# A change to a kernel

A Trainium2 kernel in Tile. Each change is traced through the code before it is run; then its result is given, and at the end why.

## The inputs

From the reference program:

~~~python
D_MODEL = 1024
BATCH = 1
SEQ = 256
DEPTH = 2
M_HEADS = 4
M_QK_DIM = 128
M_V_DIM = 256
M_QK_WIDTH = M_HEADS * M_QK_DIM
M_V_WIDTH = M_HEADS * M_V_DIM
M_CHUNK = 64
CONV_K = 4
A_Q_HEADS = 16
A_KV_HEADS = 4
A_HEAD_DIM = 64
A_GROUP = A_Q_HEADS // A_KV_HEADS
A_Q_WIDTH = A_Q_HEADS * A_HEAD_DIM
A_KV_WIDTH = A_KV_HEADS * A_HEAD_DIM
WINDOW = 128
N_BUCKETS = 32
MAX_DISTANCE = 128
D_FF = 4 * D_MODEL
EPS = 1e-6
IN_SIZES = (2 * M_QK_WIDTH, M_V_WIDTH, M_V_WIDTH, M_HEADS, M_HEADS,
            A_Q_WIDTH, A_KV_WIDTH, A_KV_WIDTH, D_MODEL, D_MODEL)
N_IN = sum(IN_SIZES)
DEPTH_2 = 1
HEAD_DIM = 64
N_HEADS_MOBA = 8
N_HEADS_SB = 8
W_MOBA = N_HEADS_MOBA * HEAD_DIM
W_SB = N_HEADS_SB * HEAD_DIM
MOBA_BLOCK = 256
MOBA_TOPK = 3
Q_CHUNK = 128
PEER_HEADS = 8
PEER_NKEYS = 128
PEER_N_EXPERTS = PEER_NKEYS * PEER_NKEYS
PEER_QDIM = 256
PEER_HALF = PEER_QDIM // 2
PEER_TOPK = 16
PEER_TOK_CHUNK = 128
RMS_EPS = 1e-6
IN_WIDTH = sum(IN_SPLITS)
_drawn_inputs = setup_inputs
def setup_inputs(seed=0):
    out = dict(first_inputs(seed))
    for name, value in second_inputs(seed + 1).items():
        if name != "x":
            out[name + "_2"] = value
    return out
def setup_inputs(seed=0):
    import zlib
    import numpy as np
    out = dict(_drawn_inputs(seed))
    spreads = {}
    factors = {'conv_b': 3.53,
     'b_igate': 64.0,
     'attn_sinks': 3.911,
     'norm1_g_2': 3.935,
     'norm2_g_2': 17.102,
     'final_norm_g_2': 27.971}
    for name, (base, spread) in spreads.items():
        noise = np.random.default_rng([zlib.crc32(name.encode()), seed]).standard_normal(out[name].shape)
        drawn = base * np.exp(spread * noise) if base else spread * noise
        out[name] = __import__('jax').numpy.asarray(drawn.astype(out[name].dtype))
    for name, factor in factors.items():
        out[name] = (out[name] * factor).astype(out[name].dtype)
    return out
~~~

## The kernel

This version passes the check below. Parts that the changes do not touch are left out, as marked.

~~~python
import math
from collections import deque
import numpy as np
import concourse.bass as bass
import concourse.tile as tile
from concourse import mybir
F32 = mybir.dt.float32
F32R = mybir.dt.float32r
F16 = mybir.dt.float16
U32 = mybir.dt.uint32
AF = mybir.ActivationFunctionType
OP = mybir.AluOpType
PSUM = bass.MemoryType.PSUM
D = 1024
T = 256
KT = 8
EPS = 1e-6
NEG = -1e30
BW = 15
PR = (1.25, 1.65, 1.6, 1.5)
PZ = 2
GI = 3
LOOK, LAG, HI, LO, RAW = 4, 1, 6, 5, 3
FIRST, PIECE = 4, 512
NC = 32
NS, NA, NX, NB = 52, 60, 84, 96
KB = 0.61
GS = 2.0 ** 15
PK_G = 0
PK_CW = 56
PK_CB = PK_CW + 64
PK_BG = PK_CB + 16
PK_SK = PK_BG + 4
PK_WG = PK_SK + 32
PK_N = PK_WG + 320
C_ID = 0
C_IO = 128
C_TRI = 256
C_CM = 384
C_ZM = 640
C_OH = 1024
C_ON = 1408
C_N = 1792
Q_HEADS = [(j, 4 + j) if j < 4 else (4 + j, 8 + j) for j in range(8)]
# ... lines 45 to 95 left out
def lay_out(inp):
# ... lines 97 to 101 left out
    def tk(w, j):
        k = w.shape[0] // 128
        n = 16 // k
        b = w[:, j * n * 128:(j + 1) * n * 128].reshape(k, 128, n, 128)
        return b.transpose(1, 2, 0, 3).reshape(128, 2048)
    def mk(w, c0, nc, k0):
        nk = 2048 // nc
        b = w[k0 * 128:(k0 + nk) * 128, c0:c0 + nc].reshape(nk, 128, nc)
        return b.transpose(1, 0, 2).reshape(128, 2048)
    order = plan()
    wst = np.empty((len(order), 128, 2048), np.float32)
    waq = [f["w_in"][l][:, offs["aq"] + aqcols] for l in range(2)]
    wba = [f["w_branch_a"][l][aqcols] for l in range(2)]
# ... lines 115 to 152 left out
    def colv(a):
        return a.reshape(-1, 128).T
# ... lines 155 to 202 left out
class Weights:
    def __init__(self, nc, pool, wst, order):
        self.nc, self.pool, self.wst, self.order = nc, pool, wst, order
        self.raw, self.his, self.halves = {}, {}, {}
        self.loaded = self.split = self.done = self.used = 0
    def load(self):
        if self.loaded < len(self.order):
            t = self.pool.tile([128, 2048], F32, name="raw", tag="raw", bufs=RAW)
            n = 1024 if self.loaded < FIRST else 2048
            for o in range(0, 2048, n):
                self.nc.sync.dma_start(t[:, o:o + n], self.wst[self.loaded][:, o:o + n])
            self.raw[self.loaded] = t
            self.loaded += 1
    def load_first(self, between):
        t = self.pool.tile([128, 2048], F32, name="raw", tag="raw", bufs=RAW)
        self.nc.sync.dma_start(t[:, :1024], self.wst[0][:, :1024])
        between()
        self.nc.sync.dma_start(t[:, 1024:], self.wst[0][:, 1024:])
        self.raw[0] = t
        self.loaded = 1
    def pieces(self, i):
        n = 1024 if i >= FIRST else PIECE
        return [slice(j, j + n) for j in range(0, 1024, n)]
    def first(self):
        p, h = divmod(self.split, 2)
        while self.loaded <= p:
            self.load()
        hi = self.pool.tile([128, 1024], F32R, name="whi", tag="whi", bufs=HI)
        for s in self.pieces(self.split):
            self.nc.scalar.copy(hi[:, s], self.raw[p][:, h * 1024:(h + 1) * 1024][:, s])
        self.his[self.split] = hi
        self.split += 1
    def second(self):
        p, h = divmod(self.done, 2)
        hi = self.his.pop(self.done)
        lo = self.pool.tile([128, 1024], F32R, name="wlo", tag="wlo", bufs=LO)
        for s in self.pieces(self.done):
            self.nc.vector.tensor_sub(lo[:, s], self.raw[p][:, h * 1024:(h + 1) * 1024][:, s], hi[:, s].bitcast(F32))
        self.halves[self.done] = (hi, lo)
        self.done += 1
        if h == 1:
            del self.raw[p]
            self.load()
    def pump(self, upto):
        n = 2 * len(self.order)
        while self.split < min(upto, n) or self.done < min(upto - LAG, n):
            if self.split < min(upto, n) and self.split <= self.done + LAG:
                self.first()
            else:
                self.second()
    def get(self, nm):
        assert self.order[self.used // 2][0] == nm, (self.order[self.used // 2], nm)
        self.pump(self.used + 1 + LOOK)
        r = self.halves.pop(self.used)
        self.used += 1
        return r
    def get_all(self, nm, n):
        self.pump(self.used + 2 + LOOK)
        r = [self.halves.pop(self.used + i) for i in range(n)]
        self.used += n
        assert self.order[(self.used - 1) // 2][0] == nm
        return r
def body(tc, wst, xt, pk_d, cst_d, alibi_d, mg_d, fg_d, sk_d, rb_d, out):
    nc = tc.nc
    with tc.tile_pool(name="main", bufs=1) as sp, tc.tile_pool(name="wk", bufs=1) as wk, \
            tc.tile_pool(name="ws", bufs=1) as wp, tc.tile_pool(name="ps", bufs=1, space=PSUM) as ps, \
            tc.tile_pool(name="dr", bufs=1, space=bass.MemoryType.DRAM) as dr, tc.manual_schedule():
        pools = {}
        def slot(tag, dt=F32, n=2048):
            return pools["at"].tile([128, n], dt, name=tag, tag=tag)
        ws = Weights(nc, wp, wst, plan())
        mm, act, dve = nc.tensor.matmul, nc.scalar.activation, nc.vector
        def bank(tag, n):
            return ps.tile([128, 512], F32, name=tag, tag=tag, bufs=n)
        def mmb():
            return bank("mm", 3)
        def acb():
            return bank("ac", 4)
        def sdb():
            return bank("sd", 1)
        def v3(t, a, b, off=0):
            return t[:, off:off + a * b].rearrange("p (a b) -> p a b", a=a)
        def cat(o, n):
            return pools["cst"][:, o - 256:o - 256 + n]
        def r8(tag):
            return v3(slot(tag, F32R), 8, T)
        XR = sp.tile([128, NB - NX, T], F32, name="X")
        X = XR[:, :8]
        nc.scalar.preload_act_table_set("exp_and_others")
        ws.load_first(lambda: [nc.sync.dma_start(X[:, 2 * j:2 * j + 2], v3(xt, 2, T, off=512 * j)) for j in range(4)])
        pk = wk.tile([128, PK_N], F32, name="pk")
        nc.scalar.dma_start(pk[:, :PK_CW], pk_d[:, :PK_CW])
        cst = wk.tile([128, 256], F32, name="cst")
# ... lines 296 to 301 left out
        ones = wk.tile([128, 256], F32, name="ones")
# ... lines 303 to 306 left out
        mhalf = wk.tile([128, 2], F32, name="mhalf")
        dve.memset(mhalf, -0.5)
        lanes = [deque(), deque(), deque()]
        clock = [0, 0.0, 1.0, 0.0, 1.0]
        pending = []
        def advance(lane):
            while lane:
                try:
                    next(lane[0])
                    return
                except StopIteration:
                    lane.popleft()
        def tick():
            clock[1] += clock[2]
            while clock[1] >= 1:
                clock[1] -= 1
                clock[0] ^= 1
                advance(lanes[clock[0]])
            clock[3] += clock[4]
            while clock[3] >= 1:
                clock[3] -= 1
                advance(lanes[2])
        def weave(gens, budget):
            gens, left = deque(gens), budget
            while gens:
                g = gens.popleft()
                try:
                    left -= next(g)
                except StopIteration:
                    continue
                gens.append(g)
                if left <= 0:
                    left += budget
                    yield
        def table_act(t, func):
            act(t, t, func)
            clock[1] -= PZ
        def idle(n):
            for _ in range(n):
                yield
        def start(gens, rate):
            clock[2] = rate
            for i, g in enumerate(gens):
                lanes[i % 2].append(g)
            return gens
        def finish(gens):
            while any(g.gi_frame is not None for g in gens):
                for lane in lanes:
                    advance(lane)
        def drain(which=(0, 1, 2)):
            while any(lanes[i] for i in which):
                for i in which:
                    advance(lanes[i])
        def flush(n=99):
            while pending and n:
                pending.pop(0)()
                n -= 1
        def three(out_ap, hi, lo, ah, al, first, last):
            mm(out_ap, hi, ah, start=first, stop=False, skip_group_check=True)
            mm(out_ap, hi, al, start=False, stop=False, skip_group_check=True)
            mm(out_ap, lo, ah, start=False, stop=last, skip_group_check=True)
        def prod_t(nm, act_parts, done, n, nk=KT, outer=(), k2=False, mid=None, keep=False, more=False):
            if k2:
                ah, al = [{k: t[:, k // 2, k % 2] for k in range(nk)} for t in act_parts]
            else:
                ah, al = [{k: t[:, k] for k in range(nk)} for t in act_parts]
            def step(p, b, w, k, o):
                s = slice(o * 128, o * 128 + 128)
                three(p[:, b * T:b * T + T], w[0][:, s], w[1][:, s], ah[k], al[k], k == 0 and b == 0, k == nk - 1)
            def first(k):
                if k % 2:
                    flush(1)
            for j in range(n):
                p = acb() if (mid or more) and j > 1 - more else mmb()
                if nk == KT and j in outer:
                    w = ws.get_all(nm, 2)
                    for k in range(nk):
                        for b in range(2):
                            step(p, b, w[b], k, k)
                        first(k)
                        if k % 2 and k < 7:
                            tick()
                elif nk == KT:
                    for b in range(2):
                        w = ws.get(nm)
                        for k in range(nk):
                            step(p, b, w, k, k)
                            first(k)
                            if k == 3 or (k == 7 and b == 0):
                                tick()
                else:
                    w = ws.get(nm)
                    for b in range(2):
                        for k in range(nk):
                            step(p, b, w, k, b * nk + k)
                            first(k)
                        if b == 0:
                            tick()
                if j == 0 and mid:
                    nop = [lambda: None]
                    pending.extend(nop * mid[2] + [mid[0]] + nop * mid[3] + [mid[1]])
                pending.append(lambda j=j, p=p: done(j, p))
                tick()
            if not keep:
                flush()
        def prod_m(nm, act_parts, done, n, nc_):
            ah, al = act_parts
            kh = 1024 // nc_
            for j in range(n):
                p = [mmb(), mmb()]
                for h in range(KT // kh):
                    hi, lo = ws.get(nm)
                    for t in range(2):
                        o = p[t][:, :nc_]
                        for kk in range(kh):
                            k = h * kh + kk
                            s = slice(kk * nc_, (kk + 1) * nc_)
                            a, b = ah[:, k, t * 128:t * 128 + 128], al[:, k, t * 128:t * 128 + 128]
                            mm(o, a, hi[:, s], start=k == 0, stop=False)
                            mm(o, a, lo[:, s], start=False, stop=False)
                            mm(o, b, hi[:, s], start=False, stop=k == KT - 1)
                        if h == 0 and t == 0:
                            flush()
                        if h < KT // kh - 1 or t == 0:
                            tick()
                pending.append(lambda j=j, p=p: done(j, p))
                tick()
            flush()
        def parts(hi, lo, src):
            nc.scalar.copy(hi, src)
            dve.tensor_sub(lo, src, hi.bitcast(F32))
        def b2(t):
            return t[:, None, :].to_broadcast([128, 2, T])
        H = [sp.tile([128, 8, T], F32R, name=n) for n in ("Hh", "Hl")]
        acc = XR[:, 8:10].rearrange("p a b -> p (a b)")
        Rb, Rb8 = XR[:, 10], XR[:, 11]
        rt = wk.tile([128, 2], F32, name="rt")
        gff = wk.tile([128, 8], F32, name="gff")
        def exp_ln():
            nc.scalar.preload_act_table_set("natural_log_exp_and_others")
        def gain(i):
            return pk[:, PK_G + 8 * i:PK_G + 8 * i + 8]
        def sum_sq(a, g=None):
            sq = None
            for j in range(4):
                new = wk.tile([128, 512], F32, name="sq", bufs=2) if j else a
                if g is None:
                    act(v3(new, 2, T), X[:, 2 * j:2 * j + 2], AF.Square)
                else:
# ... lines 456 to 465 left out
        def norm_pair(j, g):
            for k in (2 * j, 2 * j + 1):
                act(H[0][:, k], X[:, k], AF.Identity, scale=g[:, k:k + 1])
            for k in (2 * j, 2 * j + 1):
                dve.scalar_tensor_tensor(H[1][:, k], X[:, k], g[:, k:k + 1], H[0][:, k].bitcast(F32),
                                         op0=OP.mult, op1=OP.subtract)
        sums = []
        def norm_sums(*later, now=True, ahead=LOOK):
            if ahead is not None:
                ws.pump(ws.used + 2 + ahead)
            later = list(later)
            if now:
                for _ in sum_sq(acc):
                    pass
            else:
                later[:0] = [(acc, None)]
            sums[:] = [sum_sq(a, g) for a, g in later]
            lanes[2].extend(sums)
        def token_sums(*accs):
            p = sdb()
            for i, a in enumerate(accs):
                for t in range(2):
                    mm(p[:, 2 * i + t:2 * i + t + 1], a[:, t * 128:t * 128 + 128], ones[:, :1], start=True, stop=True,
                       skip_group_check=True)
            return p
        def over_tokens(p, o, r):
            for t in range(2):
                mm(p[:, o + t * 128:o + t * 128 + 128], r[:, t:t + 1].to_broadcast([128, 128]), ident, start=True,
                   stop=True, skip_group_check=True)
        def rsqrt(a):
            nc.gpsimd.tensor_tensor(a, a, mhalf[:, :a.shape[1]], op=OP.pow)
        def rsqrt_mean(out, sums, n=D):
            dve.tensor_scalar(out, sums, 1.0 / n, EPS, op0=OP.mult, op1=OP.add)
            rsqrt(out)
        def mean_a():
            finish(sums)
            rsqrt_mean(rt, token_sums(acc)[:, :2])
        def mean_b():
            p = sdb()
            over_tokens(p, 0, rt)
            dve.tensor_copy(Rb, p[:, :T])
            act(Rb8, p[:, :T], AF.Copy, scale=0.125)
        mean_r = (mean_a, mean_b, 6, 3)
        mean_0 = (mean_a, mean_b, 9, 4)
        def mean_r2(acc2):
            r1 = wk.tile([128, 4], F32, name="r1")
            def a():
                finish(sums)
                p = token_sums(acc, acc2)
                rsqrt_mean(r1[:, :2], p[:, :2])
                dve.tensor_tensor(rt, p[:, 2:4], r1[:, :2], op=OP.mult)
                dve.tensor_tensor(rt, rt, r1[:, :2], op=OP.mult)
                rsqrt_mean(rt, rt)
                dve.tensor_mul(rt, rt, r1[:, :2])
            def b():
# ... lines 521 to 525 left out
                r1b = pools["at"].tile([128, T], F32, name="r1b", tag="junk")
                dve.tensor_copy(r1b, p[:, T:])
                def rest():
                    for k in range(KT):
                        dve.scalar_tensor_tensor(X[:, k], X[:, k], gain(6)[:, k:k + 1], r1b, op0=OP.mult, op1=OP.mult)
                        if k % 2:
                            yield
                lanes[2].append(rest())
            return a, b, 11, 5
        BT = []
        def bias_load():
            BT.extend(v3(slot(f"BT{i}"), 8, T) for i in range(2))
            rb = wk.tile([32, 16], F32, name="rb")
            nc.sync.dma_start(rb, rb_d)
            oh, row = [pools["at"].tile([128, 768], F32, name="oh", tag="L", bufs=2) for _ in range(2)]
            nc.sync.dma_start(oh, cst_d[:, C_OH:])
            return rb, oh, row[:16, :384]
        def bias_table(rb, oh, row):
# ... lines 544 to 548 left out
            d = dr.tile([16, n, 384], F32, name="toep")
            nc.gpsimd.dma_start(d, row[:, None, :].to_broadcast([16, n, 384]))
            for i in range(2):
                for a in range(0, 128, n):
                    src = bass.AP(tensor=d.tensor, offset=d.offset + 8 * i * n * 384 + 127 - a,
                                  ap=[[383, n], [n * 384, 8], [1, 256]])
                    nc.gpsimd.dma_start(BT[i][a:a + n], src)
            yield
        OW = ((0, 128), (128, 256))
        def scores(j, Q, K, kblk, stick):
            p = [acb(), acb()]
            rows = [slice(64 * e, 64 * e + 64) for e in range(2)]
            if stick:
                for e, r in enumerate(rows):
                    mm(p[e][:, :T], K[r, kblk, :128], Q[r, j], start=True, stop=True)
                for e, r in enumerate(rows):
                    mm(p[e][:, T:384], K[r, kblk, 128:], Q[r, j, 128:], start=True, stop=True, skip_group_check=True)
            else:
                for e, r in enumerate(rows):
                    mm(p[e][:, :128], Q[r, j, :128], K[r, kblk, :128], start=True, stop=True)
                for e, r in enumerate(rows):
                    mm(p[e][:, 128:384], Q[r, j, 128:], K[r, kblk], start=True, stop=True, skip_group_check=True)
            return p
        def values(j, P, V, vcol, Y):
            p = acb()
            rows = [slice(64 * e, 64 * e + 64) for e in range(2)]
            cols = [slice(vcol + 64 * e, vcol + 64 * e + 64) for e in range(2)]
            for e in range(2):
                mm(p[rows[e], :T], V[:, 0, cols[e]], P[:, e, :T], start=True, stop=False, skip_group_check=True)
            for e in range(2):
                mm(p[rows[e], 128:T], V[:, 1, cols[e]], P[:, e, T:], start=False, stop=True, skip_group_check=True)
            yield
            nc.scalar.copy(Y[0][:, j], p[:, :T])
            yield
            dve.tensor_sub(Y[1][:, j], p[:, :T], Y[0][:, j].bitcast(F32))
            yield
        def soft_pair(j, Q, K, V, kblk, bias, sink, Y):
            at = pools["at"]
            sm = at.tile([128, 5, 2, 2], F32, name="sm", bufs=2)
            p = scores(j, Q, K, kblk, False)
            yield
            L = at.tile([128, 2, 384], F32, name="L", bufs=2)
            for e in range(2):
                for b, (o, w) in enumerate(OW):
                    dve.tensor_tensor_reduce(L[:, e, o:o + w], p[e][:, o:o + w], bias(e)[:, 256 - w:], 1.0,
                                             NEG if sink is None else sink[:, e:e + 1], op0=OP.add, op1=OP.max,
                                             accum_out=sm[:, 0, e, b:b + 1])
            dve.tensor_scalar_mul(sm[:, 1], sm[:, 0], -1.0)
            yield
            for e in range(2):
                for b, (o, w) in enumerate(OW):
                    act(L[:, e, o:o + w], L[:, e, o:o + w], AF.Exp, bias=sm[:, 1, e, b:b + 1],
                        accum_out=sm[:, 2, e, b:b + 1])
                if sink is not None:
                    act(sm[:, 3, e], sm[:, 1, e], AF.Exp, bias=sink[:, e:e + 1])
                yield
            if sink is not None:
                dve.tensor_add(sm[:, 2], sm[:, 2], sm[:, 3])
            dve.reciprocal(sm[:, 4], sm[:, 2])
            for b, (o, w) in enumerate(OW):
                l = L[:, :, o:o + w]
                dve.tensor_tensor(l, l, sm[:, 4, :, b:b + 1].to_broadcast([128, 2, w]), op=OP.mult)
            yield
            p = [acb(), acb()]
            for e in range(2):
                for i in range(3):
                    nc.tensor.transpose(p[e][:, i * 128:i * 128 + 128], L[:, e, i * 128:i * 128 + 128], ident)
            yield
            for e in range(2):
                nc.scalar.copy(L[:, e], p[e][:, :384])
            yield
            yield from values(j, L, V, 128 * kblk, Y)
        def stick_pair(j, Q, K, V, s, sums, Y):
            p = scores(j, Q, K, j, True)
            yield
            z = pools["at"].tile([128, 2, 384], F32, name="L", bufs=2)
            for e in range(2):
                dve.tensor_tensor(z[:, e], p[e][:, :384], cat(C_ZM, 384), op=OP.add)
            dve.scalar_tensor_tensor(s, z, -1.0, z, op0=OP.mult, op1=OP.min)
            yield
            act(s, s, AF.Exp)
            act(s, s, AF.Ln, bias=1.0)
            yield
            dve.scalar_tensor_tensor(s, z, 0.0, s, op0=OP.max, op1=OP.add)
            yield
            tri, one, hl = sums
            nc.scalar.copy(hl[:, 0], s)
            yield
            dve.tensor_sub(hl[:, 1], s, hl[:, 0].bitcast(F32))
            yield
            pa, pb = [acb()[:, :2 * n].rearrange("p (e t) -> p e t", e=2) for n in (T, 128)]
            for i in range(2):
                mm(pa, tri, hl[:, i, :, :T], start=i == 0, stop=False, skip_group_check=True)
            for i in range(2):
                mm(pa[:, :, 128:], one, hl[:, i, :, T:], start=False, stop=i == 1, skip_group_check=True)
            for i in range(2):
                mm(pb, tri, hl[:, i, :, T:], start=i == 0, stop=i == 1, skip_group_check=True)
            yield
            dve.tensor_tensor(z[:, :, :T], z[:, :, :T], pa, op=OP.subtract)
            dve.tensor_tensor(z[:, :, T:], z[:, :, T:], pb, op=OP.subtract)
            yield
            act(z, z, AF.Exp)
            yield
            yield from values(j, z, V, 128 * j, Y)
        def mixer(l):
            CV, MQt, MV, MOt = slot("CV", n=8 * 259), slot("MQ"), slot("MV", n=8 * 257), slot("MO")
            MQ, MO = v3(MQt, 8, T), v3(MOt, 2, 1024)
            AQ, KV = v3(slot("AQ"), 8, T), slot("KV")
            GBt = slot("GB")
            GB = v3(GBt, 8, T)
            HA = (r8("HA"), r8("HB"))
            AK, AV = v3(KV, 2, T), v3(KV, 2, 256, off=512)
            MV4 = MV[:, :2 * 4 * 257].rearrange("p (t h c) -> p t h c", t=2, h=4)
            CVx = CV[:, :8 * 259].rearrange("p (a b) -> p a b", a=8)
            mgb = KV[:, 1024:2048]
            (nc.gpsimd if l else nc.sync).dma_start(mgb, bass.AP(tensor=mg_d.tensor, offset=mg_d.offset + l * D,
                                             ap=[[0, 128], [1, D]]))
            wg = [pools["at"].tile([128, 160], F32R, name=n, tag="hm", bufs=2) for n in ("wgh", "wgl")]
            def ev_scaled(dst, r):
                def f(j, p):
                    dve.tensor_tensor(dst[:, 2 * j:2 * j + 2], v3(p, 2, T), b2(r), op=OP.mult)
                return f
            if l == 0:
                lanes[2].append(bias_table(*bias))
            prod_t("aq", H, ev_scaled(AQ, Rb8), 4, outer=(0,) if l else (), mid=mean_r if l else mean_0)
            parts(wg[0], wg[1], pk[:, PK_WG + 160 * l:PK_WG + 160 * l + 160])
            prod_t("ak", H, ev_scaled(AK, Rb), 1)
            def ev_av(j, p):
                for t in range(2):
                    act(AV[:, t], p[t][:, :256], AF.Copy, scale=rt[:, t:t + 1])
            prod_m("av", H, ev_av, 1, 256)
            G = acc[:4].rearrange("p (a b) -> p a b", a=2)
# ... lines 681 to 689 left out
            acol = wk.tile([128, 2, 4], F32, name="acol")
            expm = wk.tile([128, 2, 4], F32, name="expm")
            nM = pools["at"].tile([4, T], F32, name="nM")
            nMd = dr.tile([4, T], F32, name="nMd", bufs=2)
            def gates():
                ig, F = G[:, 0], G[:, 1]
                ww = pools["at"].tile([128, 2, T], F32, name="ww", tag="hm", bufs=2)
# ... lines 697 to 714 left out
                yield
                p = sdb()
                for t in range(2):
                    s = slice(t * 128, t * 128 + 128)
                    nc.tensor.transpose(p[:, 4 * t:4 * t + 4], ig[:, s], ident[:4, :4])
                    nc.tensor.transpose(p[:, 8 + 4 * t:12 + 4 * t], w2[:, s], ident[:4, :4])
                dve.tensor_copy(acol, v3(p, 2, 4))
                act(expm, v3(p, 2, 4, off=8), AF.Exp)
                dve.scalar_tensor_tensor(expm, expm, EPS, expm, op0=OP.mult, op1=OP.mult)
                yield
            c = PK_SK + 16 * l
            exp_ln()
            swa = start([soft_pair(j, AQ, AK, AV, j // 4, lambda e, j=j: BT[j // 4][:, 2 * (j % 4) + e],
                                   pk[:, c + 2 * j:c + 2 * j + 2], HA) for j in range(8)], PR[0])
            dve.memset(CVx[:, :, :3], 0.0)
            def ev_mqk(j, p):
                dve.tensor_tensor(CVx[:, 2 * j:2 * j + 2, 3:], v3(p, 2, T), b2(Rb), op=OP.mult)
            def conv():
                for c in range(8):
                    w = pk[:, PK_CW + 32 * l + 4 * c:PK_CW + 32 * l + 4 * c + 4]
                    bcol = pk[:, PK_CB + 8 * l + c:PK_CB + 8 * l + c + 1]
                    act(MQ[:, c], CVx[:, c, 0:T], AF.Identity, scale=w[:, 0:1], bias=bcol)
                    for i in range(1, 4):
                        dve.scalar_tensor_tensor(MQ[:, c], CVx[:, c, i:i + T], w[:, i:i + 1], MQ[:, c],
                                                 op0=OP.mult, op1=OP.add)
# ... lines 740 to 744 left out
                yield
            lanes[2].append(gates())
            prod_t("mqk", H, ev_mqk, 4)
            lanes[2].append(conv())
            dve.memset(MV4[:, :, :, 256:257], 1.0)
            def ev_mv(j, p):
                for t in range(2):
                    act(MV4[:, t, 2 * j:2 * j + 2, :256], v3(p[t], 2, 256), AF.Copy, scale=rt[:, t:t + 1])
            prod_m("mv", H, ev_mv, 2, 512)
            def ev_mo(j, p):
                for t in range(2):
                    act(MO[:, t, 512 * j:512 * j + 512], p[t], AF.Copy, scale=rt[:, t:t + 1])
            prod_m("mo", H, ev_mo, 2, 512)
            table_act(MOt, AF.Sigmoid)
            exp_ln()
            HM = []
            def gated():
                for t in range(2):
                    dve.tensor_mul(MO[:, t], MO[:, t], mgb)
                    yield
                nc.gpsimd.dma_start(mgb, bass.AP(tensor=nMd.tensor, offset=nMd.offset, ap=[[0, 128], [1, 4 * T]]))
                yield from idle(GI)
                HM.extend(slot(tag, F32R).rearrange("p (h e t) -> p h e t", h=4, e=2) for tag in ("CV", "AQ"))
                start([mlstm(h) for h in range(4)], PR[3])
                yield
            def mlstm(h):
                kq, nm = acb(), mgb[:, h * T:h * T + T]
                q, k = MQ[:, h], MQ[:, 4 + h]
                mm(kq[:, :T], k[:, :128], q, start=True, stop=True)
                mm(kq[:, T:384], k[:, 128:], q[:, 128:], start=True, stop=True, skip_group_check=True)
                yield
                W = pools["at"].tile([128, 2, 384], F32, name="L", bufs=2)[:, 0]
                cm = cat(C_CM, T)
                dve.scalar_tensor_tensor(W[:, :T], nm, acol[:, 0, h:h + 1], cm, op0=OP.add, op1=OP.add)
                dve.scalar_tensor_tensor(W[:, T:384], nm[:, 128:T], acol[:, 1, h:h + 1], cm[:, :128],
                                         op0=OP.add, op1=OP.add)
                yield
                act(W, W, AF.Exp)
                yield
                dve.scalar_tensor_tensor(W, kq[:, :384], 128 ** -0.5, W, op0=OP.mult, op1=OP.mult)
                yield
                N = [acb(), acb()]
                mm(N[0][:, :257], W[:, :128], MV4[:, 0, h], start=True, stop=True)
                mm(N[1][:, :257], W[:, 128:T], MV4[:, 0, h], start=True, stop=False)
                mm(N[1][:, :257], W[:, T:384], MV4[:, 1, h], start=False, stop=True)
                yield
                sm = wk.tile([128, 3, 2], F32, name="sm", bufs=3)
                junk = pools["at"].tile([128, 256], F32, name="junk")
                for t in range(2):
                    act(junk, N[t][:, :256], AF.Square, accum_out=sm[:, 0, t:t + 1])
                    act(sm[:, 1, t:t + 1], N[t][:, 256:257], AF.Square, scale=EPS ** 0.5)
                yield
                dve.tensor_tensor(sm[:, 1], sm[:, 1], expm[:, :, h], op=OP.max)
                dve.scalar_tensor_tensor(sm[:, 2], sm[:, 0], 1.0 / 256, sm[:, 1], op0=OP.mult, op1=OP.add)
                rsqrt(sm[:, 2])
                yield
                hm = pools["at"].tile([128, 2, 256], F32, name="hm", bufs=2)
                for t in range(2):
                    dve.scalar_tensor_tensor(hm[:, t], N[t][:, :256], sm[:, 2, t:t + 1],
                                             MO[:, t, 256 * h:256 * h + 256], op0=OP.mult, op1=OP.mult)
                yield
                p = acb()
                for c in range(2):
                    for t in range(2):
                        nc.tensor.transpose(p[:, c * T + t * 128:c * T + t * 128 + 128],
                                            hm[:, t, c * 128:c * 128 + 128], ident)
                yield
                nc.scalar.copy(HM[0][:, h], v3(p, 2, T))
                yield
                dve.tensor_sub(HM[1][:, h], v3(p, 2, T), HM[0][:, h].bitcast(F32))
                yield
            lanes[2].append(gated())
            prod_t("gb", H, ev_scaled(GB, Rb), 4)
            table_act(GBt, AF.Sigmoid)
            def ev_ba(j, p):
                s = slice(2 * j, 2 * j + 2)
                dve.tensor_tensor(GB[:, s], v3(p, 2, T), GB[:, s], op=OP.mult)
            finish(swa)
            prod_t("ba", HA, ev_ba, 4)
            GAt = slot("HA")
            GA = v3(GAt, 8, T)
# ... lines 826 to 828 left out
            Y = (r8("HB"), r8("KV"))
            prod_t("bm", HM, merge(GA, GB, Y), 4, k2=True)
            residual("wo", Y, gain(2 * l + 1))
        def merge(GA, GB, Y):
            def f(j, p):
                s = slice(2 * j, 2 * j + 2)
                dve.tensor_tensor(GA[:, s], v3(p, 2, T), GA[:, s], op=OP.mult)
                dve.tensor_add(GA[:, s], GA[:, s], GB[:, s])
                parts(Y[0][:, s], Y[1][:, s], GA[:, s])
            return f
        def residual(nm, Y, g):
            def ev(j, p):
                dve.tensor_add(X[:, 2 * j:2 * j + 2], v3(p, 2, T), X[:, 2 * j:2 * j + 2])
                norm_pair(j, g)
            prod_t(nm, Y, ev, 4, outer=(0,))
            norm_sums()
        def mlp(g, g2=None, acc2=None):
            U = (v3(slot("CV", F32R), 4, 512), v3(slot("MQ", F32R), 4, 512))
            RL = slot("MV")
            banks = [acb() for _ in range(4)]
            def ev_up(j, p):
                rl = RL[:, 512 * (j % 4):512 * (j % 4) + 512]
                sq = wk.tile([128, 512], F32, name="sq", bufs=2)
                dve.scalar_tensor_tensor(v3(rl, 2, T), v3(p, 2, T), 0.0, b2(Rb), op0=OP.max, op1=OP.mult)
                act(sq, rl, AF.Square)
                parts(U[0][:, j % 4], U[1][:, j % 4], sq)
            def down(kt, w, bs):
                hi, lo = w
                i, o = (kt // 2) % 4, (kt % 2) * T
                for b in bs:
                    if b == 1:
                        flush()
                    for c in (2 * b, 2 * b + 1):
                        s = slice(c * 128, c * 128 + 128)
                        three(banks[b][:, (c % 2) * T:(c % 2) * T + T], hi[:, s], lo[:, s],
                              U[0][:, i, o:o + T], U[1][:, i, o:o + T], kt == 0 and c % 2 == 0, kt == 31)
            for j in range(16):
                prod_t("up", H, lambda _, p, j=j: ev_up(j, p), 1, outer=() if j else (0,), mid=None if j else mean_r,
                       keep=True)
                if j > 1:
# ... lines 869 to 873 left out
            for b in range(4):
# ... lines 875 to 877 left out
                norm_pair(b, g)
            norm_sums(*([(acc2, g2)] if acc2 is not None else []))
        def mixer2(acc2):
            ALI = v3(slot("BT0"), 8, T)
            nc.gpsimd.dma_start(ALI, alibi_d.rearrange("p (a b) -> p a b", a=8))
            qk = [slot("MV"), slot("MO")]
            QA, KA, QB, KB = [v3(qk[i // 2], 4, T, off=1024 * (i % 2)) for i in range(4)]
            vv = slot("KV")
            VA, VB = v3(vv, 2, 512), v3(vv, 2, 512, off=1024)
            GAt, GBt = slot("HA"), slot("GB")
            GA, GB = v3(GAt, 8, T), v3(GBt, 8, T)
            ya, yb = slot("AQ", F32R), slot("HB", F32R)
            YA = (v3(ya, 4, T), v3(ya, 4, T, off=1024))
            YB = (v3(yb, 4, T), v3(yb, 4, T, off=1024))
            def ev(dst, r):
                def f(j, p):
                    dve.tensor_tensor(dst[:, 2 * j:2 * j + 2], v3(p, 2, T), b2(r), op=OP.mult)
                return f
            def ev_v(dst):
                def f(j, p):
                    for t in range(2):
                        act(dst[:, t], p[t], AF.Copy, scale=rt[:, t:t + 1])
                return f
            prod_t("qa", H, ev(QA, Rb8), 2, outer=(0,), mid=mean_r2(acc2), keep=True)
            prod_t("ka", H, ev(KA, Rb), 2, more=True)
            prod_m("va", H, ev_v(VA), 1, 512)
            exp_ln()
            moba = start([soft_pair(j, QA, KA, VA, j, lambda e, j=j: ALI[:, 2 * j + e], None, YA)
                          for j in range(4)], PR[1])
            prod_t("qb", H, ev(QB, Rb8), 2)
            prod_t("kb", H, ev(KB, Rb), 2)
            prod_m("vb", H, ev_v(VB), 1, 512)
            SS = slot("BT1")
            sr = [slot(n, F32R) for n in ("CV", "MQ")]
            tri, one = sr[0][:, :128], sr[1][:, :128]
            nc.scalar.copy(tri, cat(C_TRI, 128))
            nc.scalar.copy(one, ones[:, :128])
            hl = [t[:, 128:1664].rearrange("p (i e t) -> p i e t", i=2, e=2) for t in sr]
            stick = start([stick_pair(j, QB, KB, VB, v3(SS, 2, 384, off=1024 * (j % 2)), (tri, one, hl[j % 2]), YB)
                           for j in range(4)], PR[2])
            prod_t("g2a", H, ev(GA, Rb), 4)
            prod_t("g2b", H, ev(GB, Rb), 4)
            table_act(GAt, AF.Sigmoid)
            table_act(GBt, AF.Sigmoid)
            def ev_om(j, p):
                s = slice(2 * j, 2 * j + 2)
                dve.tensor_tensor(GA[:, s], v3(p, 2, T), GA[:, s], op=OP.mult)
            finish(moba)
            prod_t("om", YA, ev_om, 4, nk=4)
            finish(stick)
            Y = (r8("CV"), r8("MQ"))
            prod_t("os", YB, merge(GB, GA, Y), 4, nk=4)
            residual("mix", Y, gain(5))
        def peer():
            Af = pools["pr"].tile([128, NX * T], F32, name="A")
            A = v3(Af, NX, T)
            H2 = H
            def part(col, n):
                return Af[:, col:col + n]
            def blocks(i, n):
                i %= NB
                return A[:, i:i + n] if i < NX else XR[:, i - NX:i - NX + n]
            o = NS * T
            SK = v3(part(o, 2048), 16, 128)
# ... lines 942 to 949 left out
            SC = v3(part(o - 4096, 4096), 32, 128)
            i1T, i2T = [pools["pr"].tile([128, T], F16, name=n) for n in ("i1T", "i2T")]
            gT = pools["pr"].tile([128, T], F32, name="gT")
            gp = pools["pr"].tile([128, 2, T], F16, name="gp")
            io8 = pools["pr"].tile([128, 128, 8], F16, name="io8")
            dve.tensor_copy(io8, iota[:, :, None].to_broadcast([128, 128, 8]))
            def normed():
                for k in range(KT):
                    dve.scalar_tensor_tensor(A[:, k], X[:, k], gain(5)[:, k:k + 1], Rb, op0=OP.mult, op1=OP.mult)
                    if k % 2:
                        yield
            def top16(vals, idx, src):
                dve.max(out=vals[:, :8], in_=src)
                yield 0.2
                dve.max_index(out=idx[:, :8], in_max=vals[:, :8], in_values=src)
                yield 0.2
                dve.match_replace(out=src, in_to_replace=vals[:, :8], in_values=src, imm_value=-3e38)
                yield 0.2
                dve.max(out=vals[:, 8:], in_=src)
                yield 0.2
                dve.max_index(out=idx[:, 8:], in_max=vals[:, 8:], in_values=src)
                yield 0.2
            def ev_q(j, p):
                nc.scalar.copy(qs[j % 3], p)
                pending[:0] = [lambda: None, lambda: score(j)]
            def score(j):
                q = qs[j % 3]
# ... lines 977 to 983 left out
                if j == 3:
                    lanes[0].append(normed())
                lanes[2].append(weave([top16(st[:, t, 2 * j + b], it[:, t, 2 * j + b], SC[:, 4 * j + 2 * b + t])
                                       for b in range(2) for t in range(2)], KB))
                if j == 7:
                    lanes[2].append(weave([route(t) for t in range(2)], KB))
                    lanes[2].append(gate_parts())
            def route(t):
                r = NS * T + 3072 + 2432 * t
                CAND = v3(part(r, 8 * 136), 8, 136)
# ... lines 994 to 1028 left out
                mx = wk.tile([128, 8], F32, name="mx", bufs=2)
# ... lines 1030 to 1034 left out
                for q in range(2):
# ... lines 1036 to 1048 left out
                    if q == 0:
# ... lines 1050 to 1054 left out
                        yield 0.2
                yield KB
                p = acb()
                nc.tensor.transpose(p[:, :128], ef[:, t, 0], ident)
# ... lines 1059 to 1063 left out
            def gate_parts():
                dve.tensor_scalar_mul(gT, gT, GS)
                dve.tensor_copy(gp[:, 0], gT)
                dve.tensor_sub(gp[:, 1], gT, gp[:, 0])
                yield
            def gate_blocks(i0, n, psum):
# ... lines 1070 to 1072 left out
                own = max(0, min(n, NX - i0 % NB))
                tiles = [(0, own)] if own == n else [(0, own), (own, n)]
                def one_hot(out, src, c0, c, t0, m):
                    dve.tensor_tensor(out, io8[:, c0:c0 + c, :m], src[:, None, t0:t0 + m].to_broadcast([128, c, m]),
                                      op=OP.is_equal)
                def scale(t0, m, p):
                    g = p[:, :m * w].rearrange("p (t i) -> p i t", t=m)
                    if both:
                        gs = pools["pr"].tile([128, 36, 8], F32, name="gs")[:, :n, :m]
                        nc.scalar.copy(gs, g[:, :n])
                        yield
                        dve.tensor_add(gs, gs, g[:, n:])
                        g = gs
                    for a, b in tiles:
                        d = blocks(i0 + a, b - a)[:, :, t0:t0 + m]
                        dve.tensor_tensor(d, d, g[:, a:b], op=OP.mult)
                def mms(t0, m, o2, o1):
                    p = psum()
                    for i in range(m):
                        for q in range(1 if both else 2):
                            mm(p[:, i * w:i * w + w], o2[:, :, i], o1[:, :, :n, i] if both else o1[:, q, :n, i],
                               start=i == 0 and q == 0, stop=both or q == 1, skip_group_check=True)
                    return t0, m, p
                last = None
                for t0 in range(0, T, step):
                    m = min(step, T - t0)
                    o2 = pools["pr"].tile([128, 128, 8], F16, name="o2", bufs=2)
                    e1 = pools["pr"].tile([128, NA, 8], F16, name="e1")[:, :n, :m]
                    o1 = pools["pr"].tile([128, 2, NA, 8], F16, name="o1", bufs=2)
# ... lines 1102 to 1116 left out
            xs = dr.tile([128, 8 * T], F32, name="xs")
# ... lines 1118 to 1121 left out
            def ev_u(i):
                def f(_, p):
                    act(blocks(i, 2), v3(p, 2, T), AF.Gelu)
                return f
            def us(a, b):
                for i in range(a, b, 2):
                    prod_t("u", H2, ev_u(i), 1, outer=() if i else (0,), keep=True)
# ... lines 1129 to 1135 left out
            def split_w(j):
                w = (wk.tile([128, 2, T], F32R, name="wvh", tag="sq", bufs=2),
                     pools["pr"].tile([128, 2, T], F32R, name="wvl", bufs=2))
                parts(w[0], w[1], blocks(2 * j, 2))
                return w
            def v_step(i, b, w, hl, first, last):
                t, n = divmod(i, 2)
                a, c = w[0][:, b, t * 128:t * 128 + 128], w[1][:, b, t * 128:t * 128 + 128]
                hi, lo = [x[:, 512 * n:512 * n + 512] for x in hl]
                mm(banks[i], a, hi, start=first, stop=False)
                mm(banks[i], a, lo, start=False, stop=False)
                mm(banks[i], c, hi, start=False, stop=last)
# ... lines 1148 to 1172 left out
            XT = v3(part(12288, 2048), 2, D)
            XG = v3(part(14336, 2048), 2, D)
            gtb = part(16384, D)
            junk = part(17408, 512)
            fs = wk.tile([128, 2, 4], F32, name="fs")
            def finish_prep():
                x = v3(part(8192, 2048), 8, T)
                nc.gpsimd.dma_start(x, v3(xs, 8, T))
                nc.gpsimd.dma_start(gtb, bass.AP(tensor=fg_d.tensor, offset=fg_d.offset, ap=[[0, 128], [1, D]]))
                for t in range(2):
                    for n in range(2):
                        p = mmb()
                        for c in range(4):
                            nc.tensor.transpose(p[:, c * 128:c * 128 + 128], x[:, 4 * n + c, t * 128:t * 128 + 128], ident)
                        yield
                        nc.scalar.copy(XT[:, t, 512 * n:512 * n + 512], p)
                        yield
            def finish_half(i):
                t, n = divmod(i, 2)
                s = slice(512 * n, 512 * n + 512)
                xs, xg = XT[:, t, s], XG[:, t, s]
                dve.scalar_tensor_tensor(xs, banks[i], 1.0 / GS, xs, op0=OP.mult, op1=OP.add)
                act(junk, xs, AF.Square, accum_out=fs[:, t, n:n + 1])
                dve.tensor_mul(xg, xs, gtb[:, s])
                if n:
                    dve.tensor_add(fs[:, t, 2:3], fs[:, t, :1], fs[:, t, 1:2])
                    rsqrt_mean(fs[:, t, 3:], fs[:, t, 2:3])
            def finish_tile(t, queue):
                a, b = XG[:, t, :512], XG[:, t, 512:]
                o = out[0, t * 128:t * 128 + 128]
                act(a, a, AF.Copy, scale=fs[:, t, 3:])
                queue.dma_start(o[:, :512], a)
                dve.tensor_scalar(b, b, fs[:, t, 3:], None, op0=OP.mult)
                nc.sync.dma_start(o[:, 512:], b)
# ... lines 1207 to 1223 left out
        with tc.tile_pool(name="at", bufs=1) as pools["at"]:
# ... lines 1225 to 1235 left out
            pools["cst"] = pools["at"].tile([128, C_OH - 256], F32, name="catt")
# ... lines 1237 to 1243 left out
        with tc.tile_pool(name="pr", bufs=1) as pools["pr"]:
            peer()
_OUTS = [((1, T, D), "float32")]
def kernel(**inputs):
# ... lines 1248 to 1251 left out
    for name, a in lay_out(inputs).items():
        arrays[f"in_{name}_dram"] = a
        args.append(nc.dram_tensor(f"in_{name}_dram", a.shape, mybir.dt.from_np(a.dtype), kind="ExternalInput").ap())
    for i, (shape, dtype) in enumerate(_OUTS):
        dt = mybir.dt.from_np(np.dtype(dtype))
        args.append(nc.dram_tensor(f"out_{i}_dram", shape, dt, kind="ExternalOutput").ap())
# ... lines 1258 to 1262 left out
~~~

## The check

Each version is built for the chip and then run in the instruction-level simulator with its race detector on. The run must end, and the outputs must be finite and agree with the reference within bounds. A version can fail by a data race, a semaphore race, a deadlock, NaN or inf, wrong values, a read of memory that it has not written, or a refusal by the build. The simulator fills memory that was never written with NaN and refuses most reads of bytes that still belong to an earlier tile. Tile gives a tile its slot at its first write; tiles of one tag take their slots in the order in which the code first writes them, while other ready work may be reordered; a deadlock over slots is found when the kernel is built.

## Change 1, to the kernel above

~~~diff
--- before.py
+++ after.py
@@ -24,6 +24,7 @@
 FIRST, PIECE = 4, 512
 NC = 32
 NS, NA, NX, NB = 52, 60, 84, 96
+TILES = "tiles"
 KB = 0.61
 GS = 2.0 ** 15
 PK_G = 0
@@ -321,7 +322,7 @@
             while clock[1] >= 1:
                 clock[1] -= 1
                 clock[0] ^= 1
-                advance(lanes[clock[0]])
+                advance(lanes[clock[0]] or lanes[1 - clock[0]])
             clock[3] += clock[4]
             while clock[3] >= 1:
                 clock[3] -= 1
@@ -349,6 +350,23 @@
             for i, g in enumerate(gens):
                 lanes[i % 2].append(g)
             return gens
+        def together(a, b):
+            left, tiled = [a, b], True
+            while left:
+                for g in list(left):
+                    try:
+                        r = next(g)
+                    except StopIteration:
+                        left.remove(g)
+                        continue
+                    if not tiled or g is left[-1]:
+                        yield
+                tiled = bool(left) and r is TILES
+        def start_pairs(gens, rate):
+            clock[2] = rate
+            twos = [together(gens[i], gens[i + 1]) for i in range(0, len(gens), 2)]
+            lanes[0].extend(twos)
+            return twos
         def finish(gens):
             while any(g.gi_frame is not None for g in gens):
                 for lane in lanes:
@@ -616,7 +634,7 @@
             yield
             for e in range(2):
                 nc.scalar.copy(L[:, e], p[e][:, :384])
-            yield
+            yield TILES
             yield from values(j, L, V, 128 * kblk, Y)
         def stick_pair(j, Q, K, V, s, sums, Y):
             p = scores(j, Q, K, j, True)
@@ -648,7 +666,7 @@
             dve.tensor_tensor(z[:, :, T:], z[:, :, T:], pb, op=OP.subtract)
             yield
             act(z, z, AF.Exp)
-            yield
+            yield TILES
             yield from values(j, z, V, 128 * j, Y)
         def mixer(l):
             CV, MQt, MV, MOt = slot("CV", n=8 * 259), slot("MQ"), slot("MV", n=8 * 257), slot("MO")
@@ -724,7 +742,7 @@
                 yield
             c = PK_SK + 16 * l
             exp_ln()
-            swa = start([soft_pair(j, AQ, AK, AV, j // 4, lambda e, j=j: BT[j // 4][:, 2 * (j % 4) + e],
+            swa = start_pairs([soft_pair(j, AQ, AK, AV, j // 4, lambda e, j=j: BT[j // 4][:, 2 * (j % 4) + e],
                                    pk[:, c + 2 * j:c + 2 * j + 2], HA) for j in range(8)], PR[0])
             dve.memset(CVx[:, :, :3], 0.0)
             def ev_mqk(j, p):
@@ -765,7 +783,7 @@
                 nc.gpsimd.dma_start(mgb, bass.AP(tensor=nMd.tensor, offset=nMd.offset, ap=[[0, 128], [1, 4 * T]]))
                 yield from idle(GI)
                 HM.extend(slot(tag, F32R).rearrange("p (h e t) -> p h e t", h=4, e=2) for tag in ("CV", "AQ"))
-                start([mlstm(h) for h in range(4)], PR[3])
+                start_pairs([mlstm(h) for h in range(4)], PR[3])
                 yield
             def mlstm(h):
                 kq, nm = acb(), mgb[:, h * T:h * T + T]
@@ -902,7 +920,7 @@
             prod_t("ka", H, ev(KA, Rb), 2, more=True)
             prod_m("va", H, ev_v(VA), 1, 512)
             exp_ln()
-            moba = start([soft_pair(j, QA, KA, VA, j, lambda e, j=j: ALI[:, 2 * j + e], None, YA)
+            moba = start_pairs([soft_pair(j, QA, KA, VA, j, lambda e, j=j: ALI[:, 2 * j + e], None, YA)
                           for j in range(4)], PR[1])
             prod_t("qb", H, ev(QB, Rb8), 2)
             prod_t("kb", H, ev(KB, Rb), 2)
@@ -913,7 +931,7 @@
             nc.scalar.copy(tri, cat(C_TRI, 128))
             nc.scalar.copy(one, ones[:, :128])
             hl = [t[:, 128:1664].rearrange("p (i e t) -> p i e t", i=2, e=2) for t in sr]
-            stick = start([stick_pair(j, QB, KB, VB, v3(SS, 2, 384, off=1024 * (j % 2)), (tri, one, hl[j % 2]), YB)
+            stick = start_pairs([stick_pair(j, QB, KB, VB, v3(SS, 2, 384, off=1024 * (j % 2)), (tri, one, hl[j % 2]), YB)
                            for j in range(4)], PR[2])
             prod_t("g2a", H, ev(GA, Rb), 4)
             prod_t("g2b", H, ev(GB, Rb), 4)
~~~

### Trace

1. The hunks in order.
   - A global `TILES` string is added.
   - `tick` now calls `advance(lanes[clock[0]] or lanes[1 - clock[0]])`.
   - New `together` and `start_pairs` merge two generators and queue the pairs on `lanes[0]`.
   - `soft_pair` and `stick_pair` yield `TILES` before `values`.
   - `swa`, `mlstm`, `moba` and `stick` are started with `start_pairs`.
   - Only instruction order changes. The tags concerned are PSUM `ac` (4), `L` (2), `sm` (2 in `at`, 3 in `wk`), `hm` (2), `junk` (1), plus, of the slots written, `BT1`, `CV`, `MQ`, `AQ`, `HA`, `HB`. No tile, shape or operand is new.

2. Control flow of `together(a, b)`.
   - Trip one has `tiled` True. `next(a)` runs and `a` is not `left[-1]`, so there is no yield. `next(b)` runs, then yields.
   - `r` is None, so `tiled` becomes False.
   - In middle trips a steps and yields, then b steps and yields.
   - When b's result is `TILES`, the following trip runs both first segments of `values` back to back, then yields once. After it `r` is None again.
   - In the last trip a raises and is removed, b raises and is removed, and `bool(left)` is False, so the loop ends.
   - Could `r` be unbound? Both generators yield at least once on trip one, so it is bound.
   - The list is copied by `list(left)`, so the removals are safe.

3. Does `finish` still work? `swa`, `moba` and `stick` now hold the `together` generators. Their `gi_frame` becomes None when `advance` meets their StopIteration. All sit in `lanes[0]`, which `finish` advances, so the loop ends with every inner generator exhausted.

4. PSUM `ac`, 4 banks, for `soft_pair`.
   - `scores` takes 2 for a and 2 for b, so 4 are live.
   - a's `tensor_tensor_reduce` reads free 2, and b's free 2.
   - The transposes then take 2 and 2, again 4. `nc.scalar.copy(L[:, e], p[e][:, :384])` for a and then b frees them all before the `TILES` trip.
   - `values` takes 1 and 1. `dve.tensor_sub(Y[1][:, j], ...)` frees them.
   - When a pair ends, `advance` pops it and starts the next pair in the same call, taking 4. By then both subs stand earlier in the code.
   - A fifth first write never precedes the last read of an older bank within this queue.

5. The same count for `stick_pair`. Its scores hold 4, freed by the two adds into `z`. `pa, pb` of a and b hold 4, freed by the subtracts of each. The values hold 2. The peak is 4.

6. `mlstm`: `kq` holds 1 and 1, freed by the multiply into `W` of a and then of b. `N` takes 2 and 2, so 4. Both `hm` steps (a's, then b's) precede a's final `p = acb()`. The peak is 4 here too.

7. Could another `ac` user run alongside?
   - `prod_t` takes `acb()` only with `mid` or `more`. In `mixer` that is "aq", before `swa` starts. In `mixer2` it is "qa" and "ka", and "ka" flushes before `moba` starts.
   - "mqk", "gb", "ba", "qb", "kb", "g2a", "g2b", "om" and "os" use `mmb`.
   - `gates` uses `sdb` in its printed part.
   - `mlstm` pairs are appended behind `swa` on the same lane, and `stick` pairs behind `moba`. Two families therefore never overlap, whereas two lanes could let them. Bank pressure does not rise.

8. SBUF ring tags.
   - `L` has 2 buffers: one for a, one for b. The next pair writes only after both `values` matmuls, which are the last readers, are in the code.
   - `sm` in `at` has 2, one each. `wk` `sm` has 3 for 2 live. `hm` has 2 for 2 live, last read by the transposes before the pair ends.
   - `junk` has one buffer. a's four `act` calls finish their use of it inside one step, so b's tile follows on ScalarE.

9. Hand-indexed scratch: does a pair share any? `SS` uses `off=1024 * (j % 2)` and `hl[j % 2]`. The pairs are (0,1) and (2,3), so a has parity 0 and b parity 1. Each view of 768 columns stays inside its 1024. Parity 0 is reused by j=2 only after j=0 ended. The shared `tri` and `one` are only read. `Y` columns are indexed by `j` and differ within a pair.

10. TensorE row tiles.
    - The Trainium skill's PSUM page warns that different row tiles must not write one bank and quadrant at the same time.
    - `scores` with `e=0` reads partitions 0-63 into `p[0]`, and `e=1` reads 64-127 into `p[1]`. Now a's four matmuls are directly followed by b's four, but b's `p` are two other banks, all four being live together.
    - Reusing a bank needs its DVE or ScalarE reads to have completed, which the tile release orders.
    - `values` uses K=128 with outputs at partitions 0-63 and 64-127. These are column tiles of one row tile, which may share a bank. The `start=True` of each `e` clears only its own quadrants, as the same skill page states. The back-to-back a and b `values` use separate banks, so neither clears the other's bits.

11. Reads before writes in code order.
    - `BT` is read by the second `soft_pair` segment. `bias_table` is queued on lane 2 before "aq", and "aq", "ak" and "av" tick many times before `swa` exists. Its body is partly left out. Lane 2's rate is untouched here.
    - `mlstm` reads `MQ`, `acol`, `expm`, `mgb` and `MO`. It is started by `gated`, behind `gates` and `conv` on lane 2. `HM` reuses `AQ`; its first write comes after every `swa` pair on the FIFO lane, so the `AQ` readers precede it.
    - `qb`, `kb` and `vb` are all flushed before `stick` starts.

12. Completion before the consumers. "ba" follows `finish(swa)`, "om" follows `finish(moba)`, and "os" follows `finish(stick)`. What ends `mlstm` before "bm" stands in lines 826 to 828, left out. `drain` and `finish` both cover lane 0 by default, and `start_pairs` leaves nothing outside it.

13. The `or` fallback. Two empty deques give an empty deque, and `advance` returns. In `peer`, `normed` on `lanes[0]` may run at every clock rather than every second one. It writes `A[:, k]` for k below 8, columns 0 to 2047, while `SC` begins at column 9216. It reads `X` and `Rb`, already produced. The place of `qs` is left out; `normed` is still queued at j == 3 as before. Dependencies are tracked by Tile, so an earlier issue gives no unordered access.

14. Weighing. No fault was found. The riskiest change is four `ac` banks held by one pair, with a new pair starting in the very call that ends the old one. It is closed by `dve.tensor_sub(Y[1][:, j], p[:, :T], ...)` standing before the last yield of `values`. The hidden lines around `mlstm`'s end and `peer` leave a small doubt. The forecast is a pass.

Verdict before the run: it passes the check (chance of passing: 88 in 100).

### Result

The version passed the check. It also gave the right result on a Trainium2 chip.

## Why change 1 passed

A near version deadlocked:

~~~text
DeadlockException: Deadlock detected!
Tile raw_720 (needed by I-721, InstDMACopy from kernel.py::214) is waiting for a slot of tag 'raw' (without tag= or offset=, a tile's tag is its name) of pool 'ws' (bufs=3); all of that tag's slots are held by raw_452, raw_513, raw_609.
Tile L_708 (needed by I-709, InstCustomDveAnt from kernel.py::608) is waiting for a slot of tag 'L' (without tag= or offset=, a tile's tag is its name) of pool 'at' (bufs=2); all of that tag's slots are held by L_683, L_702.
[cut]
~~~

From that version to this one:

~~~diff
--- before.py
+++ after.py
@@ -364,5 +364,8 @@
                 tiled = bool(left) and r is TILES
         def start_pairs(gens, rate):
-            return start([together(gens[i], gens[i + 1]) for i in range(0, len(gens), 2)], rate)
+            clock[2] = rate
+            twos = [together(gens[i], gens[i + 1]) for i in range(0, len(gens), 2)]
+            lanes[0].extend(twos)
+            return twos
         def finish(gens):
             while any(g.gi_frame is not None for g in gens):
@@ -781,5 +784,5 @@
                 yield from idle(GI)
                 HM.extend(slot(tag, F32R).rearrange("p (h e t) -> p h e t", h=4, e=2) for tag in ("CV", "AQ"))
-                start([mlstm(h) for h in range(4)], PR[3])
+                start_pairs([mlstm(h) for h in range(4)], PR[3])
                 yield
             def mlstm(h):
~~~

The place most easily broken is tag `L`, with `bufs=2`. One pair of `soft_pair` or `stick_pair` holds both slots until the `values` matmuls read `P`, and one pair of `mlstm` holds both until the `N` matmuls. `lanes[0].extend(twos)` keeps it right. The second pair's `scores` are reached only when `advance` has popped the first pair, so every reader of both `L` tiles already stands earlier in the code. The `mlstm` pairs queue on that lane behind `swa`.

The near version passed the merged generators to `start`, whose `lanes[i % 2].append(g)` put the pairs on both lanes. Four generators could then be live over two slots. Its `mlstm` generators were also spread over both lanes, where one could meet a pair still running.

The message shows `L_708` waiting while `L_683` and `L_702` hold the tag. The waiting instruction is likely the `tensor_tensor_reduce` of a third generator. Later Vector work that the holders need is likely queued behind it, and `raw_720` is likely held up in turn, since the `tensor_sub` of `second` reads `raw` on that engine.

The rule, two slots per tag granted at first write in code order, comes from the code and the check. The near version never reached a chip.

The trace in hindsight. The forecast was right. Steps 7 and 8 decided it: one FIFO lane, and both `L` slots read before the next pair writes. Step 14 names four `ac` banks as the riskiest point; the near run broke on `L`, which step 8 had closed.

Step 8 is false in "a's four `act` calls finish their use of it": only two of the four write `junk`, the other two write `sm`. Step 7 is false in naming "qa" as a user of `acb()`: it has `mid` but only two passes, so `j > 1 - more` never holds and it takes `mmb()` alone. Neither slip changes the forecast.

Steps 11, 12 and 13 rested partly on left-out lines (`bias_table`, the end of `mlstm`, the place of `qs`). The pass settles those doubts for this version in the simulator, and the correct chip result settles them there for the run made.

To carry over. When generators are merged so that one queue entry holds every slot of a tag, check that no second lane can run another entry using that tag before the first has issued its last reader.
